# A change to a kernel

A Trainium2 kernel in Tile. Each change is traced through the code before it is run; then its result is given, and at the end why.

## The inputs

From the reference program:

~~~python
D_MODEL = 1024
BATCH = 1
SEQ = 2048
DEPTH = 2
CHUNK = 64
MIX_WIDTH = D_MODEL
ATT_HEADS = 8
ATT_HEAD_DIM = 64
ATT_WIDTH = ATT_HEADS * ATT_HEAD_DIM
LEFT_CHUNKS = 8
BAND = (LEFT_CHUNKS + 1) * CHUNK
REL_CLIP = 256
RET_HEADS = 4
RET_HEAD_DIM = 128
RET_WIDTH = RET_HEADS * RET_HEAD_DIM
SPLIT_WIDTHS = (ATT_WIDTH, ATT_WIDTH, ATT_WIDTH, ATT_WIDTH,
                RET_WIDTH, RET_WIDTH, RET_WIDTH, RET_WIDTH)
IN_WIDTH = sum(SPLIT_WIDTHS)
EPS = 1e-6
ROPE_BASE = 10000.0
NEG_INF = -1e30
kernel_name = "hybrid_chunked_attn_retention"
_drawn_inputs = setup_inputs
def setup_inputs(seed: int = 0) -> dict:
    key = jax.random.key(seed)
    kx, kg, ki, ko, kb, kf = jax.random.split(key, 6)
    x = jax.random.normal(kx, (BATCH, SEQ, D_MODEL), jnp.float32)
    positions = jnp.arange(SEQ, dtype=jnp.int32)
    norm_gain = 1.0 + 0.02 * jax.random.normal(kg, (DEPTH, D_MODEL), jnp.float32)
    w_in = jax.random.normal(ki, (DEPTH, D_MODEL, IN_WIDTH), jnp.float32) * D_MODEL ** -0.5
    w_out = jax.random.normal(ko, (DEPTH, MIX_WIDTH, D_MODEL), jnp.float32) * MIX_WIDTH ** -0.5
    rel_bias = 0.1 * jax.random.normal(kb, (DEPTH, ATT_HEADS, 2 * REL_CLIP + 1), jnp.float32)
    final_gain = 1.0 + 0.02 * jax.random.normal(kf, (D_MODEL,), jnp.float32)
    return {"x": x, "positions": positions, "norm_gain": norm_gain, "w_in": w_in,
            "w_out": w_out, "rel_bias": rel_bias, "final_gain": final_gain}
def setup_inputs(seed=0):
    import zlib
    import numpy as np
    out = dict(_drawn_inputs(seed))
    spreads = {}
    factors = {'rel_bias': 8.0, 'final_gain': 2.703}
    for name, (base, spread) in spreads.items():
        noise = np.random.default_rng([zlib.crc32(name.encode()), seed]).standard_normal(out[name].shape)
        drawn = base * np.exp(spread * noise) if base else spread * noise
        out[name] = __import__('jax').numpy.asarray(drawn.astype(out[name].dtype))
    for name, factor in factors.items():
        out[name] = (out[name] * factor).astype(out[name].dtype)
    return out
~~~

## The kernel

This version passes the check below. Parts that the changes do not touch are left out, as marked.

~~~python
from contextlib import ExitStack
import concourse.bass as bass
import concourse.tile as tile
from concourse import mybir
from concourse.masks import make_identity
from concourse._compat import with_exitstack
F16 = mybir.dt.float16
BF16 = mybir.dt.bfloat16
F32 = mybir.dt.float32
I32 = mybir.dt.int32
AF = mybir.ActivationFunctionType
ALU = mybir.AluOpType
AX = mybir.AxisListType
PSUM = bass.MemoryType.PSUM
DRAM = bass.MemoryType.DRAM
P = 128
EPS = 1e-6
HALF_PI = 1.5707963267948966
RELW = 767
NEG = -1e20
LN_PSC = 10 * 0.6931471805599453
@with_exitstack
def hybrid_trunk(ctx: ExitStack, tc: tile.TileContext, x, pos, gain, gcol, w_in, w_out, rel, fgain,
                 invf, dmask, dcol, out):
    nc = tc.nc
    SEQ, D = x.shape
    DEPTH = w_in.shape[0]
    KT = D // P
    NT = SEQ // P
    NS = SEQ // 512
    NSW = 4
    act, dve, pool, pe, sp = nc.scalar, nc.vector, nc.gpsimd, nc.tensor, nc.sync
    E = mybir.EngineType
    ctx.enter_context(tc.manual_schedule(engines={E.PE, E.Activation, E.DVE, E.Pool}))
    cp = ctx.enter_context(tc.tile_pool(name="cp", bufs=1))
    b1 = ctx.enter_context(tc.tile_pool(name="b1", bufs=1))
    b2 = ctx.enter_context(tc.tile_pool(name="b2", bufs=2))
    b3 = ctx.enter_context(tc.tile_pool(name="b3", bufs=3))
    hp = ctx.enter_context(tc.tile_pool(name="hp", bufs=NS))
    w4 = ctx.enter_context(tc.tile_pool(name="w4", bufs=3))
    gp = ctx.enter_context(tc.tile_pool(name="gp", bufs=5))
    dp = ctx.enter_context(tc.tile_pool(name="dp", bufs=1, space=DRAM))
    psD = ctx.enter_context(tc.tile_pool(name="psD", bufs=3, space=PSUM))
    psS = ctx.enter_context(tc.tile_pool(name="psS", bufs=1, space=PSUM))
    psR = ctx.enter_context(tc.tile_pool(name="psR", bufs=3, space=PSUM))
    warm = cp.tile([P, 1], F32, tag="warm", name="warm")
    pool.memset(warm, 0.0)
    act.activation(warm, warm, AF.Sin)
    ones = cp.tile([P, 1], BF16, tag="ones", name="ones")
    pool.memset(ones, 1.0)
    ident = cp.tile([P, P], F32, tag="ident", name="ident")
    make_identity(nc, ident)
    mhalf = cp.tile([P, 1], F32, tag="mhalf", name="mhalf")
    pool.memset(mhalf, -0.5)
    lnp = cp.tile([P, 1], F32, tag="lnp", name="lnp")
    pool.memset(lnp, LN_PSC)
    invf_sb = cp.tile([P, 1], F32, tag="invf", name="invf_sb")
    gsb = cp.tile([P, DEPTH * KT], F32, tag="gsb", name="gsb")
    dcs = cp.tile([P, 12], F32, tag="dcs", name="dcs")
    rdc = cp.tile([P, 4], F32, tag="rdc", name="rdc")
    y_d = [dp.tile([P, D], F32, tag=f"y_d{t}", name=f"y_d{t}") for t in range(NT)]
    x_d = [dp.tile([P, D], F32, tag=f"x_d{t}", name=f"x_d{t}") for t in range(NT)]
    tab_d = [dp.tile([P, 2, 512], F32, tag=f"tab{n}", name=f"tab{n}") for n in range(NS)]
    TWO_PI = 6.283185307179586
    P1 = TWO_PI * 4096.0
    PA, PB, PC, PD = 25600.0, 134.0, 1.921875, 84.0 / 16384.0
    PE_ = P1 - PA - PB - PC - PD
    QA = 6.28125
    QB = round((TWO_PI - QA) * 2.0 ** 21) / 2.0 ** 21
    QC = TWO_PI - QA - QB
    MAGIC = 12582912.0
    PI_CL = 3.14159250259399414
    def tables(n, wk):
        ang, r, k2, k = (wk[:, i * 256:(i + 1) * 256] for i in range(4))
        pi = k2.bitcast(I32)
        for hf in range(2):
            o = n * 512 + hf * 256
            sp.dma_start(pi[hf * 64:(hf + 1) * 64, :], pos[None, o:o + 256].to_broadcast([64, 256]))
        yield
        def mulsub(dst, kk, c):
            dve.scalar_tensor_tensor(out=dst, in0=kk, scalar=-c, in1=dst, op0=ALU.mult, op1=ALU.add)
        def rnd(dst, src, mul):
            dve.tensor_scalar(dst, src, mul, MAGIC, op0=ALU.mult, op1=ALU.add)
            dve.tensor_scalar(dst, dst, -MAGIC, None, op0=ALU.add)
        dve.tensor_copy(ang, pi)
        dve.tensor_scalar(ang, ang, invf_sb[:, 0:1], None, op0=ALU.mult)
        yield
        rnd(k, ang, 1.0 / P1)
        yield
        for c in (PA, PB, PC):
            mulsub(ang, k, c)
            yield
        dve.tensor_scalar(k2, k, -(PD + PE_), None, op0=ALU.mult)
        dve.tensor_tensor(k2, k2, ang, op=ALU.add)
        yield
        rnd(k2, k2, 1.0 / TWO_PI)
        yield
        for kk, c in ((k2, QA), (k, PD), (k2, QB), (k, PE_), (k2, QC)):
            mulsub(ang, kk, c)
            yield
        dve.tensor_scalar(ang, ang, PI_CL, -PI_CL, op0=ALU.min, op1=ALU.max)
        dve.tensor_scalar(k, ang, HALF_PI, -TWO_PI, op0=ALU.is_gt, op1=ALU.mult)
        yield
        dve.tensor_tensor(k, k, ang, op=ALU.add)
        dve.tensor_scalar(k, k, HALF_PI, PI_CL, op0=ALU.add, op1=ALU.min)
        yield
        act.activation(r, ang, AF.Sin)
        act.activation(k2, k, AF.Sin)
        yield
        dve.tensor_scalar(ang, r, -1.0, None, op0=ALU.mult)
        yield
        parts = wk[:, 0:768].rearrange("p (a c) -> p a c", c=256)
        for h in range(2):
            for hf in range(2):
                sp.dma_start(tab_d[n][h * 64:h * 64 + 64, :, hf * 256:hf * 256 + 256],
                             parts[hf * 64:hf * 64 + 64, h:3:2 - h])
        tab_done.add(n)
        yield
    TAB_STEPS = 19
    class St:
        pass
    def norm_scale(sq, nm, ig=None, k=14):
        e = b2.tile([P, 1], I32, tag="p2e", name=f"e{nm}")
        s = b2.tile([P, 1], I32, tag="p2s", name=f"s{nm}", bufs=8)
        i = b2.tile([P, 1], I32, tag="p2i", name=f"i{nm}", bufs=12)
        dve.tensor_scalar(e, sq.bitcast(I32), 24, 23, op0=ALU.logical_shift_right, op1=ALU.logical_shift_left)
        dve.tensor_scalar(s, e, -1.0, float((190 + k) << 23), op0=ALU.mult, op1=ALU.add)
        dve.tensor_scalar(i, e, float((64 - k) << 23), None, op0=ALU.add)
        if ig is not None:
            dve.tensor_tensor(i.bitcast(F32), i.bitcast(F32), ig, op=ALU.mult)
        return s.bitcast(F32), i.bitcast(F32)
    gains = {}
    def gain_load(l):
        g = gains[l]
        g.b = cp.tile([P, D], F32, tag="gb", name=f"gb{l}")
        sp.dma_start(g.b, gain[l:l + 1, :].to_broadcast([P, D]))
    def gain_scale(l):
        g = gains[l] = St()
        small = lambda tag, w=1, t=F32: b2.tile([P, w], t, tag=tag, name=f"{tag}{l}", bufs=1)
        m, gk = small("gsq", KT), small("gsk", KT)
        ss, i2, e2 = small("gss"), small("gs2", 1, I32), small("gs3", 1, I32)
        raw = gsb[:, l * KT:(l + 1) * KT]
        dve.tensor_tensor_reduce(out=m, in0=raw, in1=raw, scale=1.0, scalar=0.0, op0=ALU.mult, op1=ALU.add, accum_out=ss)
        mb = lowp(ss, f"g{l}")
        yield
        s_, i_ = norm_scale(allsum(mb, f"g{l}", 2.0 ** -60), f"g{l}", None, -1)
        g.i = b2.tile([P, 1], F32, tag="gi", name=f"gi{l}")
        dve.tensor_copy(g.i, i_)
        dve.tensor_scalar(gk, raw, s_[:, 0:1], None, op0=ALU.mult)
        dve.tensor_tensor(gk, gk, gk, op=ALU.mult)
        dve.tensor_tensor(gk, gk, gk, op=ALU.mult)
        dve.tensor_tensor_reduce(out=m, in0=gk, in1=gk, scale=1.0, scalar=0.0, op0=ALU.mult, op1=ALU.add, accum_out=ss)
        mb = lowp(ss, f"h{l}")
        yield
        m2 = allsum(mb, f"h{l}", 2.0 ** -60)
        dve.tensor_scalar(e2, m2.bitcast(I32), 23, None, op0=ALU.logical_shift_right)
        dve.tensor_scalar(e2, e2, 9.0, None, op0=ALU.add)
        dve.tensor_scalar(e2, e2, 3, 23, op0=ALU.logical_shift_right, op1=ALU.logical_shift_left)
        dve.tensor_scalar(i2, e2, float(111 << 23), None, op0=ALU.add)
        g.m = b2.tile([P, 1], F32, tag="gm", name=f"gm{l}")
        g.e = b2.tile([P, 1], F32, tag="ge", name=f"ge{l}")
        dve.tensor_tensor(g.i, g.i, i2.bitcast(F32), op=ALU.mult)
        dve.scalar_tensor_tensor(out=g.m, in0=g.i, scalar=2.0 ** -20 / D, in1=g.i, op0=ALU.mult, op1=ALU.mult)
        dve.scalar_tensor_tensor(out=g.e, in0=g.i, scalar=2.0 ** -20 * EPS, in1=g.i, op0=ALU.mult, op1=ALU.mult)
        yield
    def mul_cols(tag, a, b, c, nm, bufs=3):
        t_ = b2.tile([P, 1], F32, tag=tag, name=f"{tag}{nm}", bufs=bufs)
        act.activation(t_, a, AF.Copy, scale=c)
        if b is not None:
            act.activation(t_, t_, AF.Copy, scale=b[:, 0:1])
        return t_
    hT = {}
    ring = {}
    def squares(xt, nm, junk):
        ss = b2.tile([P, 1], F32, tag="ss", name=f"ss{nm}", bufs=4)
        act.activation(junk, xt, AF.Square, accum_out=ss)
        return ss
    def rms_of(ss, m, e, nm):
        dve.tensor_scalar(ss, ss, m, e, op0=ALU.mult, op1=ALU.add)
        rs = b2.tile([P, 1], F32, tag="rs", name=f"rs{nm}", bufs=4)
        pool.tensor_tensor(rs, ss, mhalf, op=ALU.pow)
        return rs
    def hT_of(l, n):
        if (l, n) not in hT:
            h_ = hp.tile([P, 2 * KT, 512], F16, tag="hT", name=f"hT{l}_{n}")
            hT[l, n] = (h_[:, 0:KT], h_[:, KT:2 * KT], h_)
        return hT[l, n]
    def halves_of(rows):
        return rows[:, 0:D], rows[:, D:2 * D], rows
    def row_pair(nm):
        return halves_of(b2.tile([P, 2560], F16, tag="spq", name=f"rw{nm}")[:, 0:2 * D])
    def rows_hi(rows, xt, s_=None):
        act.activation(rows[0], xt, AF.Copy, scale=1.0 if s_ is None else s_[:, 0:1])
    def rows_lo(rows, xt, s_=None):
        if s_ is None:
            dve.tensor_tensor(rows[1], xt, rows[0], op=ALU.subtract)
        else:
            dve.scalar_tensor_tensor(out=rows[1], in0=xt, scalar=s_[:, 0:1], in1=rows[0], op0=ALU.mult, op1=ALU.subtract)
    def transpose_rows(rows, dst):
        sp.dma_start_transpose(out=dst, in_=rows[2])
    def cols_of(l, t):
        return tuple(h_[:, :, t % 4 * P:(t % 4 + 1) * P] for h_ in hT_of(l, t // 4))
    class Tok:
        def __init__(self, t, xt, rows):
            self.t, self.x, self.rows, self.nm = t, xt, rows, f"n0_{t}"
            self.hh, self.hl, self.h = cols_of(0, t)
        def sq(self):
            self.ss = b2.tile([P, 1], F32, tag="ss", name=f"ss{self.nm}", bufs=4)
            act.activation(self.hh, self.x.rearrange("p (k c) -> p k c", c=P), AF.Square, accum_out=self.ss)
        def rs(self):
            self.r = rms_of(self.ss, gains[0].m, gains[0].e, self.nm)
        def mul(self):
            dve.scalar_tensor_tensor(out=self.x, in0=self.x, scalar=self.r[:, 0:1], in1=gains[0].b, op0=ALU.mult,
                                     op1=ALU.mult)
        def tr(self):
            self.pt = []
            for h in range(2):
                pt = psR.tile([P, KT // 2, P], F32, tag="small", name=f"pt{self.nm}_{h}")
                for kt in range(KT // 2):
                    c = (h * KT // 2 + kt) * P
                    pe.transpose(pt[:, kt, :], self.x[:, c:c + P], ident)
                self.pt.append(pt)
        def hi(self):
            if self.rows is not None:
                self.rw = halves_of(self.rows)
                act.activation(self.rw[0], self.x, AF.Copy)
                return
            for h in range(2):
                act.activation(self.hh[:, h * KT // 2:(h + 1) * KT // 2, :], self.pt[h], AF.Copy)
        def lo(self):
            if self.rows is not None:
                dve.tensor_tensor(self.rw[1], self.x, self.rw[0], op=ALU.subtract)
                return
            for h in range(2):
                ks = slice(h * KT // 2, (h + 1) * KT // 2)
                dve.tensor_tensor(self.hl[:, ks, :], self.pt[h], self.hh[:, ks, :], op=ALU.subtract)
        def dma(self):
            transpose_rows(self.rw, self.h)
    TSEC = (0, 1, 4, 5)
    VSEC = (2, 6, 3, 7)
    def load_sec(src, nm, halves=False):
        v = src.rearrange("(k p) c -> p k c", p=P)
        if not halves:
            st = w4.tile([P, KT, P], F32, tag="w4", name=f"st{nm}")
            sp.dma_start(st, v)
            return [(st, 0, KT)]
        h = KT // 2
        st = [b2.tile([P, 3 - i, 512], F16, tag=("rot2", "rot3")[i], name=f"st{nm}_{i}") for i in range(2)]
        st = [t_[:, 0:2].rearrange("p a c -> p (a c)").bitcast(F32).rearrange("p (k c) -> p k c", c=P) for t_ in st]
        for i in range(2):
            sp.dma_start(st[i], v[:, i * h:(i + 1) * h, :])
        return [(st[i], i * h, (i + 1) * h) for i in range(2)]
    keep = lambda i: i
    def sumsq(sts, nm, dst):
        m1 = b2.tile([P, len(sts)], F32, tag="m1", name=f"m1{nm}", bufs=4)
        for i, (st, k0, k1) in enumerate(sts):
            act.activation(st if dst is None else dst[:, k0:k1, :], st, AF.Square, accum_out=m1[:, i:i + 1])
        if len(sts) == 2:
            dve.tensor_tensor(m1[:, 0:1], m1[:, 0:1], m1[:, 1:2], op=ALU.add)
        return m1[:, 0:1]
    def lowp(m1, nm):
        mb = b2.tile([P, 1], BF16, tag="mb", name=f"mb{nm}", bufs=4)
        dve.tensor_copy(mb, m1)
        return mb
    def allsum(mb, nm, lo=2.0 ** -60, ps=None):
        if ps is None:
            ps = psR.tile([P, 512], F32, tag="small", name=f"ms{nm}")
        pe.matmul(ps[:, 0:1], ones.to_broadcast([P, P]), mb, start=True, stop=True)
        m2 = b2.tile([P, 1], F32, tag="m2", name=f"m2{nm}")
        dve.tensor_scalar(m2, ps[:, 0:1], lo, None, op0=ALU.max)
        return m2
    def convert(sts, dh, dl, s_):
        for (st, k0, k1) in sts:
            act.activation(dh[:, k0:k1, :], st, AF.Copy, scale=s_[:, 0:1])
        yield
        for (st, k0, k1) in sts:
            dve.scalar_tensor_tensor(out=dl[:, k0:k1, :], in0=st, scalar=s_[:, 0:1], in1=dh[:, k0:k1, :],
                                     op0=ALU.mult, op1=ALU.subtract)
        yield
# ... lines 280 to 282 left out
    def T_units(g, iv, nm, j):
        if j == 1:
            g.c = mul_cols("c", iv[0], iv[1], 2.0 ** 9, nm)
            g.nc = mul_cols("nc", g.c, None, -1.0, nm)
            g.ci = b2.tile([P, 1], F32, tag="ci", name=f"ci{nm}", bufs=3)
            dve.reciprocal(g.ci, g.c)
        if j == 3:
            g.qk = mul_cols("qk", iv[2], iv[3], 1.0, nm)
            dve.tensor_scalar(g.msk, g.msk, g.rd, 2.0 ** (-7 - g.s), op0=ALU.mult, op1=ALU.mult)
    class Sections:
        def __init__(self, l, s, g, halves=False):
            g.msk = b2.tile([P, P], F32, tag="msk", name=f"msk{l}_{s}")
            sp.dma_start(g.msk, dmask[:, s, :])
            g.rd, g.s = rdc[:, s:s + 1], s
            self.l, self.s, self.g, self.halves = l, s, g, halves
            self.nm = f"T{l}_{s}"
            self.sts, self.sq, self.iv, self.sv = [], [None] * 4, [None] * 4, [None] * 4
            g.h = b3.tile([P, 4, KT, P], F16, tag="wh", name=f"wh{self.nm}")
            g.l = b3.tile([P, 4, KT, P], F16, tag="wl", name=f"wl{self.nm}")
        def load(self, j):
            o = TSEC[j] * 512 + self.s * P
            self.sts.append(load_sec(w_in[self.l, :, o:o + P], f"{self.nm}{j}", self.halves))
        def square(self, j):
            nm = f"{self.nm}{j}"
            self.sq[j] = lowp(sumsq(self.sts[j], nm, self.g.h[:, j]), nm)
        def scale(self, j):
            nm = f"{self.nm}{j}"
            self.sv[j], self.iv[j] = norm_scale(allsum(self.sq[j], nm), nm, gains[self.l].i)
        def split(self, j):
            g, iv, nm = self.g, self.iv, self.nm
            yield from convert(self.sts[j], g.h[:, j], g.l[:, j], self.sv[j])
            g.tdone = j + 1
            T_units(g, iv, nm, j)
# ... lines 316 to 344 left out
    def prep_V(l, s, g):
        nm = f"V{l}_{s}"
        g.vh = b3.tile([P, KT, 512], F16, tag="wh", name=f"wh{nm}")
        g.vl = b3.tile([P, KT, 512], F16, tag="wl", name=f"wl{nm}")
        c0 = s * P
        sts = []
        def ld(j):
            o = VSEC[j] * 512 + c0
            sts.append(load_sec(w_in[l, :, o:o + P], f"{nm}{j}"))
        def sq(j):
            return sumsq(sts[j], f"{nm}{j}", g.vh[:, :, j * P:(j + 1) * P])
        def cv(j, s_):
            return convert(sts[j], g.vh[:, :, j * P:(j + 1) * P], g.vl[:, :, j * P:(j + 1) * P], s_)
        def rest(k):
            for _ in range(k):
                yield
# ... lines 361 to 389 left out
    def prep_V_next(l, g):
        nm = f"V{l}_0"
# ... lines 392 to 394 left out
        for j in (2, 3):
            st = b2.tile([P, KT, P], F32, tag="q", name=f"st{nm}{j}")
# ... lines 397 to 399 left out
        g.vh = b3.tile([P, KT, 512], F16, tag="wh", name=f"wh{nm}")
        g.vl = b3.tile([P, KT, 512], F16, tag="wl", name=f"wl{nm}")
# ... lines 402 to 416 left out
    def prep_Omax(l, go):
        nm = f"O{l}"
        mm = b2.tile([P, 1], F32, tag="omax", name=f"omax{nm}")
# ... lines 420 to 434 left out
        go.os = b2.tile([P, 1], F32, tag="o_s", name=f"o_s{l}")
        go.oi = b2.tile([P, 1], F32, tag="o_i", name=f"o_i{l}")
# ... lines 437 to 439 left out
    def prep_O(l, c, g, go):
        nm = f"O{l}_{c}"
        g.vh = b3.tile([P, KT, 512], F16, tag="wh", name=f"wh{nm}")
        g.vl = b3.tile([P, KT, 512], F16, tag="wl", name=f"wl{nm}")
        sts = [load_sec(w_out[l, :, c * 512:c * 512 + P], f"{nm}0")]
        yield
        for j in range(4):
            if j < 3:
                o = c * 512 + (j + 1) * P
                sts.append(load_sec(w_out[l, :, o:o + P], f"{nm}{j + 1}"))
            yield from convert(sts[j], g.vh[:, :, j * P:(j + 1) * P], g.vl[:, :, j * P:(j + 1) * P], go.os)
    toep = {}
    NH = 4 * 2 * DEPTH
    rel_d = dp.tile([NH, RELW + 1], F32, tag="rel_d", name="rel_d")
    def rel_reverse():
        c8 = (RELW + 1) // P
        rl = b2.tile([P, D], F32, tag="q", name="rl")
        rt = b1.tile([P, c8, NH], F32, tag="dT", name="rt")
        anti = b1.tile([P, KT, P], F16, tag="ktok", name="anti").rearrange("p k c -> p (k c)").bitcast(F32)[:, 0:P]
# ... lines 459 to 464 left out
        ps = psR.tile([P, c8, NH], F32, tag="small", name="rlt")
# ... lines 466 to 469 left out
        for hf in range(2):
            pr = psR.tile([P, c8 // 2, P], F32, tag="small", name=f"rlr{hf}")
# ... lines 472 to 477 left out
    def bias_scratch(l, s):
        for hh in range(2):
            h = 2 * s + hh
            d = dp.tile([P * RELW], F32, tag=f"toep{h % 4}", name=f"toep{l}_{h}")
            i = sp.dma_start(d.rearrange("(p w) -> p w", w=RELW),
                             rel_d[l * 8 + h:l * 8 + h + 1, 1:RELW + 1].to_broadcast([P, RELW]))
            if (l, s) != (0, 0):
                tc.keep_in_program_order(i)
            toep[l, h] = d
        yield
    def bias_tiles(l, s, g):
        g.bias = []
        for hh in range(2):
            h = 2 * s + hh
            bt = b3.tile([P, 640], F32, tag="bias", name=f"bias{l}_{h}")
            sp.dma_start(bt, toep[l, h][127:127 + P * (RELW - 1)].rearrange("(p w) -> p w", w=RELW - 1)[:, 0:640])
            yield
            pool.memset(bt[64:128, 0:64], NEG)
            pool.memset(bt[0:64, 576:640], NEG)
            act.activation(bt, bt, AF.Copy, scale=g.ci[:, 0:1])
            g.bias.append(bt)
            yield
    pipe = []
    def flow(k=0):
        if len(pipe) > k:
            pipe.pop(0)()
    deferred = []
    def later(k, fn):
        deferred.append([k, fn])
    def tick():
        due = []
        for d in deferred:
            d[0] -= 1
            if d[0] <= 0:
                due.append(d)
        for d in due:
            deferred.remove(d)
            d[1]()
    def dense_T(l, s, n, g, st):
        hh, hl, _ = hT[l, n]
        nm = f"{l}_{s}_{n}"
        st.tab = b1.tile([P, 2, 512], F32, tag="tab", name=f"tab{nm}")
        def tab_load():
            while n not in tab_done:
                pull(1)
            sp.dma_start(st.tab, tab_d[n])
        first = (l, s, n) == (0, 0, 0)
        def soon(fn):
            if first:
                fn()
            else:
                later(1, fn)
        def evacuate(j, ps):
            if j == 0:
                st.q = b2.tile([P, 2, 2, 512], F16, tag="q", name=f"q{nm}")
                st.qk = b1.tile([P, 2, 2, 512], F16, tag="qk", name=f"qk{nm}")
                qq = st.qk[:, 0]
                act.activation(qq[:, 0, :], ps, AF.Copy, scale=2.0 ** -16)
                def q_rest():
                    dve.scalar_tensor_tensor(out=qq[:, 1, :], in0=ps, scalar=2.0 ** -16, in1=qq[:, 0, :], op0=ALU.mult,
                                             op1=ALU.subtract)
                    for hx in range(2):
                        for half in range(2):
                            sp.dma_start(st.q[half * 64:half * 64 + 64, hx], qq[hx * 64:hx * 64 + 64])
                soon(q_rest)
            elif j == 1:
                st.k = b3.tile([P, 2, 512], F16, tag="k", name=f"k{nm}")
                kk = st.qk[:, 1]
                act.activation(kk[:, 0, :], ps, AF.Copy, scale=2.0 ** -16)
                def k_rest():
                    dve.scalar_tensor_tensor(out=kk[:, 1, :], in0=ps, scalar=2.0 ** -16, in1=kk[:, 0, :], op0=ALU.mult,
                                             op1=ALU.subtract)
                    for half in range(2):
                        for hx in range(2):
                            sp.dma_start(st.k[half * 64:half * 64 + 64, hx], kk[hx * 64:hx * 64 + 64, half])
                soon(k_rest)
            else:
                w = 5 - j
                rot = b2.tile([P, w, 512], F16, tag=f"rot{j}", name=f"rot{nm}_{j}")
                f32 = lambda t_: t_.rearrange("p a c -> p (a c)").bitcast(F32)
                if j == 2:
                    st.tmp = b1.tile([P, 2, 2, 512], F16, tag="qk", name=f"tmp{nm}")
# ... lines 560 to 563 left out
                def swap(rot=rot, raw=raw, j=j):
# ... lines 565 to 567 left out
                    def turned(out_, x_, y_, op):
                        return lambda: dve.tensor_tensor(out_, x_, y_, op=op)
                    def upper():
                        act.activation(rot[:, 0], raw, AF.Copy)
                    def lower():
                        dve.tensor_tensor(rot[:, 1], raw, rot[:, 0], op=ALU.subtract)
                    def third():
                        act.activation(rot[:, 2], rot[:, 0], AF.Copy, scale=2.0 ** -11)
                    def tokens():
                        st.kt = b1.tile([P, KT, P], F16, tag="ktok", name=f"kt{nm}")
                        sp.dma_start_transpose(out=st.kt, in_=rot.rearrange("p a c -> p (a c)"))
# ... lines 579 to 596 left out
        if first:
            ps = [psD.tile([P, 512], F32, tag="dense", name=f"dT{nm}_{j}") for j in range(2)]
            for (j, a) in ((0, 0), (0, 1), (0, 2), (1, 0), (1, 1), (1, 2), (0, 3), (1, 3)):
                cs = slice(a * P, (a + 1) * P)
                m = 0
                for (w_, h_) in ((g.h, hh), (g.h, hl), (g.l, hh)):
                    for kt in range(KT):
                        pe.matmul(ps[j][:, cs], w_[:, j, kt, :], h_[:, kt, cs], start=(m == 0), stop=(m == 23))
                        m += 1
                yield
            for j in range(2):
                evacuate(j, ps[j])
                yield
        second = (l, s) == (0, 0) and n > 0
        if second:
            ps = [psD.tile([P, 512], F32, tag="dense", name=f"dT{nm}_{j}") for j in range(2)]
            m = 0
            for (j, a) in ((j, a) for a in range(4) for j in range(2)):
                while g.tdone <= j:
                    pull(1)
                cs = slice(a * P, (a + 1) * P)
                for i, (w_, h_) in enumerate((w_, h_) for (w_, h_) in ((g.h, hh), (g.l, hh), (g.h, hl)) for kt in range(KT)):
                    kt = i % KT
                    pe.matmul(ps[j][:, cs], w_[:, j, kt, :], h_[:, kt, cs], start=(i == 0), stop=(i == 23))
                    m += 1
                    if m % 32 == 0 and m < 192:
                        yield
                if a == 3:
                    evacuate(j, ps[j])
            yield
        for j in range(2 if first or second else 0, 4):
            if j == 2 and not first:
                tab_load()
            if first:
                ps = psR.tile([P, 512], F32, tag="small", name=f"dT{nm}_{j}")
            else:
                ps = psD.tile([P, 512], F32, tag="dense", name=f"dT{nm}_{j}")
            while g.tdone <= j:
                pull(1)
            m = 0
            terms = ((g.h, hh), (g.l, hh), (g.h, hl))
            order = [(kt, w) for w in terms for kt in range(KT)] if j == 0 else [(kt, w) for kt in range(KT) for w in terms]
            for kt, (w_, h_) in order:
                pe.matmul(ps, w_[:, j, kt, :], h_[:, kt, :], start=(m == 0), stop=(m == 23))
                m += 1
                if m in (8, 16) or (m == 24 and first):
                    yield
            evacuate(j, ps)
            yield
    def dense_V(l, s, n, g, st):
        hh, hl, _ = hT[l, n]
        nm = f"{l}_{s}_{n}"
        st.v = b3.tile([P, 4, 2, 129], F16, tag="v", name=f"v{nm}")
        pool.memset(st.v[:, :, :, 64:65], 1.0)
        st.rv, st.g = [], []
        while g.vdone < 4:
            pull(1)
        for a in range(4):
            ps = psD.tile([P, 512], F32, tag="dense", name=f"dV{nm}_{a}")
            m = 0
            terms = ((g.vh, hh), (g.vh, hl), (g.vl, hh))
            for kt, (w_, h_) in ([(kt, w) for w in terms for kt in range(KT)] if a == 0 else
                                 [(kt, w) for kt in range(KT) for w in terms]):
                pe.matmul(ps, h_[:, kt, a * P:(a + 1) * P], w_[:, kt, :], start=(m == 0), stop=(m == 23))
                m += 1
                if m in (8, 16):
                    yield
            rv = gp.tile([P, 3, P], F16, tag="rv", name=f"rv{nm}_{a}")
            gt = gp.tile([P, 256], F32, tag="gt", name=f"gt{nm}_{a}")
            pv_ = ps[:, 0:P].rearrange("p (h d) -> p h d", h=2)
            vh_ = st.v[:, a, :, 0:64]
            act.activation(vh_, pv_, AF.Copy, scale=2.0 ** -16)
            act.activation(gt, ps[:, 256:512], AF.Tanh, scale=g.ugh[:, 0:1])
            act.activation(rv[:, 0], ps[:, P:256], AF.Copy, scale=g.urv[:, 0:1])
            act.activation(rv[:, 2], rv[:, 0], AF.Copy, scale=2.0 ** -11)
            def rests(a=a, ps=ps, pv_=pv_, vh_=vh_, rv=rv, gt=gt):
                dve.scalar_tensor_tensor(out=st.v[:, a, :, 65:129], in0=pv_, scalar=2.0 ** -16, in1=vh_,
                                         op0=ALU.mult, op1=ALU.subtract)
                dve.scalar_tensor_tensor(out=rv[:, 1], in0=ps[:, P:256], scalar=g.urv[:, 0:1], in1=rv[:, 0],
                                         op0=ALU.mult, op1=ALU.subtract)
                dve.scalar_tensor_tensor(out=gt, in0=gt, scalar=1.0, in1=ps[:, 256:512], op0=ALU.add, op1=ALU.mult)
            later(1, rests)
            st.rv.append(rv)
            st.g.append(gt)
            yield
    def attention(l, s, n, g, st, prev, nxt):
        units = []
        for a in range(4):
            for hx in range(2):
                units.append((a, hx))
        left = [2] * 4
        def finished(a):
            left[a] -= 1
            if left[a] == 0:
                t = 4 * n + a
                sp.dma_start(y_d[t].rearrange("p (a s c) -> p a s c", a=2, c=P)[:, :, s],
                             st.g[a].rearrange("p (a c) -> p a c", a=2))
        def qk(a, hx):
            u = St()
            u.a, u.hx = a, hx
            u.nm = f"{l}_{s}_{n}_{a}_{hx}"
            u.nb = nb = min(5, 4 * n + a + 1)
            u.w = w = nb * P
            u.kts = [(st if t // 4 == n else prev, t % 4) for t in range(4 * n + a + 1 - nb, 4 * n + a + 1)]
            S = psS.tile([P, 1024], F32, tag="S", name=f"S{u.nm}")
            cs = slice(a * P, (a + 1) * P)
            cuts = sorted({0, nb} | {j for j in range(nb) if u.kts[j] == (st, 0) or j == 4})
            for j0, j1 in zip(cuts, cuts[1:]):
                q_, a_ = u.kts[j0]
                k_ = q_.k[:, hx, a_ * P:(a_ + j1 - j0) * P]
                o = S[:, j0 * P:j1 * P]
                pe.matmul(o, st.q[:, hx, 0, cs], k_, start=True, stop=False)
                pe.matmul(o, st.q[:, hx, 1, cs], k_, start=False, stop=True)
            spq = b2.tile([P, 2560], F16, tag="spq", name=f"spq{u.nm}")
            v, pq = spq[:, 0:1280].bitcast(F32)[:, 0:w], spq[:, 1280:2560]
            m = b2.tile([P, 1], F32, tag="mq", name=f"mq{u.nm}")
            dve.tensor_tensor_reduce(out=v, in0=S[:, 0:w], in1=g.bias[hx][:, 640 - w:640], scale=g.nc[:, 0:1],
                                     scalar=3.0e38, op0=ALU.add, op1=ALU.min, accum_out=m)
            pool.tensor_tensor(m, m, lnp, op=ALU.add)
            act.activation(v, v, AF.Exp, bias=m[:, 0:1], scale=-1.0)
            act.activation(pq[:, 0:w], v, AF.Copy)
            pool.tensor_tensor(pq[:, w:2 * w], v, pq[:, 0:w], op=ALU.subtract)
            u.p = b2.tile([P, 10, P], F16, tag="pT", name=f"pT{u.nm}")[:, 0:2 * nb, :]
            later(1, lambda: sp.dma_start_transpose(out=u.p, in_=pq[:, 0:2 * w]))
            return u
        def pv(u):
            if u.hx == 0:
                ring["o"] = psR.tile([P, 4, P], F32, tag="small", name=f"o{u.nm}")
            o2 = ring["o"]
            o = o2[:, u.hx]
            for b, (q_, a_) in enumerate(u.kts):
                v_ = q_.v[:, a_, u.hx, :]
                pe.matmul(o[:, 0:65], u.p[:, b, :], v_[:, 0:65], start=(b == 0), stop=False)
                pe.matmul(o[:, 0:64], u.p[:, b, :], v_[:, 65:129], start=False, stop=False)
                pe.matmul(o[:, 0:65], u.p[:, u.nb + b, :], v_[:, 0:65], start=False, stop=(b == u.nb - 1))
            if u.hx == 0:
                return
            def out_():
                rl = b2.tile([P, 2], F32, tag="rl", name=f"rl{u.nm}")
                dve.reciprocal(rl, o2[:, 0:2, 64])
                dve.tensor_scalar(rl, rl, g.ka[:, 0:1], None, op0=ALU.mult)
                for hx in range(2):
                    y = st.g[u.a][:, hx * 64:hx * 64 + 64]
                    dve.scalar_tensor_tensor(out=y, in0=o2[:, hx, 0:64], scalar=rl[:, hx:hx + 1], in1=y, op0=ALU.mult,
                                             op1=ALU.mult)
                finished(u.a)
            later(1, out_)
        ret = retention(l, s, n, g, st, finished)
        for i, (a, hx) in enumerate(units):
            flow(1)
            u = qk(a, hx)
            yield
            if hx == 1:
                if a < 3:
                    decayed(l, s, n, g, st, a + 1)
                elif nxt is not None:
                    decayed(*nxt, 0)
            yield
            if hx == 1:
                next(ret, None)
            elif a == 0 and (l, s, n) == (0, 0, 0):
                decayed(l, s, n, g, st, 0)
            pipe.append(lambda u=u: pv(u))
            yield
    def products(out_, pairs):
        for i, (w_, m_) in enumerate(pairs):
            pe.matmul(out_, w_, m_, start=(i == 0), stop=(i + 1 == len(pairs)))
    def upper_of(dst, src):
        act.activation(dst[:, 0], src, AF.Copy, scale=2.0 ** -11)
    def rest_of(dst, src):
        dve.scalar_tensor_tensor(out=dst[:, 1], in0=dst[:, 0], scalar=-2.0 ** 11, in1=src, op0=ALU.mult, op1=ALU.add)
    def decayed(l, s, n, g, st, a):
        nm = f"{l}_{s}_{4 * n + a}"
        cs = slice(a * P, (a + 1) * P)
        ring["rr"] = psR.tile([P, 512], F32, tag="small", name=f"r1{nm}")
        r1 = ring["rr"][:, 3 * P:4 * P]
        products(r1, [(st.rk[:, i, cs], st.rq[:, j, cs]) for i, j in ((0, 0), (0, 1), (1, 0))])
        def upper():
            st.dT = b1.tile([P, 2, P], F16, tag="dT", name=f"dT{nm}")
            upper_of(st.dT, r1)
        later(1, lambda: dve.tensor_tensor(r1, r1, g.msk, op=ALU.mult))
        later(2, upper)
        later(3, lambda: rest_of(st.dT, r1))
    def retention(l, s, n, g, st, finished):
        for a in range(4):
            t = 4 * n + a
            nm = f"{l}_{s}_{t}"
            cs = slice(a * P, (a + 1) * P)
            last = t == NT - 1
            dT = st.dT
            r2 = ring.pop("rr", None)
            if r2 is None:
                r2 = psR.tile([P, 512], F32, tag="small", name=f"r2{nm}")
            rv = st.rv[a]
            terms = [(dT[:, 0], rv[:, 0]), (dT[:, 0], rv[:, 1])]
            if t > 0:
                sh = ring["halves"]
                terms += [(st.rq[:, 0, cs], sh[:, 0]), (st.rq[:, 1, cs], sh[:, 0]), (st.rq[:, 2, cs], sh[:, 1])]
            products(r2[:, 0:P], terms + [(dT[:, 1], rv[:, 2])])
            if not last:
                kh, kl = st.kt[:, a, :], st.kt[:, 4 + a, :]
                products(r2[:, P:2 * P], [(kh, rv[:, 0]), (kh, rv[:, 1]), (kl, rv[:, 0])])
                if t == 0:
                    ring["state"] = b1.tile([P, P], F32, tag="state", name=f"state{nm}")
                ns = ring["state"]
                sh = ring["halves"] = b1.tile([P, 2, P], F16, tag="sh", name=f"sh{nm}")
                def add(r2=r2, ns=ns, t=t):
                    if t > 0:
                        dve.scalar_tensor_tensor(out=ns, in0=r2[:, P:2 * P], scalar=2.0 ** (-7 - s), in1=ns,
                                                 op0=ALU.mult, op1=ALU.add)
                    else:
                        dve.tensor_scalar(ns, r2[:, P:2 * P], 2.0 ** (-7 - s), None, op0=ALU.mult)
                later(1, add)
                later(2, lambda sh=sh, ns=ns: upper_of(sh, ns))
                later(4, lambda sh=sh, ns=ns: rest_of(sh, ns))
                later(5, lambda ns=ns: act.activation(ns, ns, AF.Copy, scale=(1.0 - 2.0 ** (-5 - s)) ** P))
            ss = b2.tile([P, 1], F32, tag="rss", name=f"rss{nm}")
            def root(ss=ss):
                dve.tensor_scalar(ss, ss, g.ra[:, 0:1], g.re[:, 0:1], op0=ALU.mult, op1=ALU.add)
                pool.tensor_tensor(ss, ss, mhalf, op=ALU.pow)
            def fin(t=t, a=a, r2=r2, ss=ss, nm=nm):
                y = st.g[a][:, P:256]
                dve.scalar_tensor_tensor(out=y, in0=r2[:, 0:P], scalar=ss[:, 0:1], in1=y, op0=ALU.mult, op1=ALU.mult)
                finished(a)
            later(2, lambda r2=r2, ss=ss: act.activation(r2[:, 2 * P:3 * P], r2[:, 0:P], AF.Square,
                                                         accum_out=ss))
            later(3, root)
            later(4, fin)
            yield
    def y_load(l, t):
        u = St()
        u.nm = f"y{l}_{t}"
        u.t = t
        if t < 8:
            u.y = w4.tile([P, D], F32, tag="w4", name=f"yy{u.nm}")
        else:
            u.y = b2.tile([P, D], F32, tag="q", name=f"yy{u.nm}")
        sp.dma_start(u.y, y_d[t])
        return u
    def x_load(l, u):
        if l + 1 == DEPTH or u.t < 12:
            f = (hT[l, 0] if l + 1 == DEPTH else hT_of(l + 1, NS - 1))[u.t // 2 % 2].rearrange("p k c -> p (k c)").bitcast(F32)
            u.x = f[:, u.t % 2 * D:(u.t % 2 + 1) * D]
        else:
            u.x = w4.tile([P, D], F32, tag="w4", name=f"xx{u.nm}")
        sp.dma_start(u.x, x[u.t * P:(u.t + 1) * P, :] if l == 0 else x_d[u.t])
    def y_squares(u):
        u.m = b2.tile([P, 1], F32, tag="ym", name=f"ym{u.nm}")
        u.rows = row_pair(u.nm)
        act.activation(u.rows[0], u.y, AF.Square, accum_out=u.m)
    def y_scale(u, go):
        dve.tensor_scalar(u.m, u.m, 2.0 ** -100, None, op0=ALU.max)
        u.sy, iy = norm_scale(u.m, u.nm)
        u.sc = b2.tile([P, 1], F32, tag="osc", name=f"osc{u.nm}", bufs=4)
        dve.tensor_tensor(u.sc, iy, go.oi, op=ALU.mult)
    def y_turn(u):
        if u.t + 1 == NT:
            u.h, u.lo = (b2.tile([P, 10, P], F16, tag="pT", name=f"y{c}{u.nm}")[:, 0:KT, :] for c in "hl")
            sp.dma_start_transpose(out=u.h, in_=u.rows[0])
            sp.dma_start_transpose(out=u.lo, in_=u.rows[1])
        else:
            yT = b1.tile([P, 2 * KT, P], F16, tag=("tab", "qk")[u.t % 2], name=f"yT{u.nm}")
            u.h, u.lo = yT[:, 0:KT], yT[:, KT:2 * KT]
            transpose_rows(u.rows, yT)
    def final(t, xt, at):
        def sq():
            return squares(xt, f"f{t}", psS.tile([P, D], F32, tag="S", name=f"fj{t}"))
        def mul(rs):
            keep(dve.scalar_tensor_tensor(out=xt, in0=xt, scalar=rs[:, 0:1], in1=ring["fg"], op0=ALU.mult, op1=ALU.mult))
            sp.dma_start(out[t * P:(t + 1) * P, :], xt)
        r = []
        at(2, lambda: r.append(sq()))
        at(3, lambda: r.append(rms_of(r[0], 1.0 / D, EPS, f"f{t}")))
        at(5, lambda: mul(r[1]))
    def residual(l, t, xt, at, rows, on_pe):
        hh, hl, hboth = cols_of(l, t)
        nm = f"n{l}_{t}"
        u = St()
        def sq():
            u.ss = squares(xt.rearrange("p (k c) -> p k c", c=P), nm, hh)
        def root():
            u.rs = rms_of(u.ss, gains[l].m, gains[l].e, nm)
        def mul():
            u.x = xt if on_pe or rows is not None else psS.tile([P, D], F32, tag="S", name=f"xn{nm}")
            dve.scalar_tensor_tensor(out=u.x, in0=xt, scalar=u.rs[:, 0:1], in1=gains[l].b, op0=ALU.mult, op1=ALU.mult)
        def turn():
            u.p = psS.tile([P, KT, P], F32, tag="S", name=f"pt{nm}")
            for kt in range(KT):
                pe.transpose(u.p[:, kt, :], xt[:, kt * P:(kt + 1) * P], ident)
        def upper():
            if on_pe:
                act.activation(hh, u.p, AF.Copy)
            else:
                u.rows = halves_of(rows) if rows is not None else row_pair(nm)
                rows_hi(u.rows, u.x)
        def lower():
            if on_pe:
                dve.tensor_tensor(hl, u.p, hh, op=ALU.subtract)
            else:
                rows_lo(u.rows, u.x)
        at(2, sq)
        at(3, root)
        if on_pe:
            at(5, mul)
            at(7, turn)
            at(8, upper)
            at(9, lower)
        else:
            at(4, mul)
            at(5, upper)
            at(6, lower)
            at(7, lambda: transpose_rows(u.rows, hboth))
    def final_half(t, xt, c):
        lo, hi = xt[:, 0:512], xt[:, 512:1024]
        junk = psS.tile([P, D], F32, tag="S", name=f"fj{t}_{c}")
        ss = b2.tile([P, 1], F32, tag="ss", name=f"ssf{t}_{c}", bufs=4)
        act.activation(junk[:, 0:512], (lo, hi)[c], AF.Square, accum_out=ss)
        if c == 0:
            dve.tensor_scalar(ss, ss, 1.0 / D, EPS, op0=ALU.mult, op1=ALU.add)
            ring["fss"] = ss
            pool.tensor_tensor(lo, lo, ring["fg"][:, 0:512], op=ALU.mult)
            return
        dve.scalar_tensor_tensor(out=ss, in0=ss, scalar=1.0 / D, in1=ring["fss"], op0=ALU.mult, op1=ALU.add)
        rs = b2.tile([P, 1], F32, tag="rs", name=f"rsf{t}", bufs=4)
        pool.tensor_tensor(rs, ss, mhalf, op=ALU.pow)
        dve.scalar_tensor_tensor(out=hi, in0=hi, scalar=rs[:, 0:1], in1=ring["fg"][:, 512:1024], op0=ALU.mult,
                                 op1=ALU.mult)
        act.activation(lo, lo, AF.Copy, scale=rs[:, 0:1])
        sp.dma_start(out[t * P:(t + 1) * P, :], xt)
    def wout_first(l, go, us):
        us.append(y_load(l, 0))
        x_load(l, us[0])
        us.append(y_load(l, 1))
        u, v = us
        for fns in ((), (lambda: y_squares(u),), (lambda: y_scale(u, go),), (lambda: rows_hi(u.rows, u.y, u.sy),),
                    (lambda: rows_lo(u.rows, u.y, u.sy), lambda: y_squares(v)), (lambda: y_turn(u), lambda: y_scale(v, go)),
                    (lambda: rows_hi(v.rows, v.y, v.sy),), (lambda: rows_lo(v.rows, v.y, v.sy),)):
            yield
            for fn in fns:
                fn()
        yield
    def wout(l, go, gc, us, wT=None):
        end = l + 1 == DEPTH
        halves = [(t, c) for t in range(NT) for c in range(2)]
        if not end:
            halves[-3], halves[-2] = halves[-2], halves[-3]
        events = {}
        for r in range(6 * NT):
            T, i = divmod(r, 6)
            t, c = halves[r // 3]
            u = us[t]
            if ring["att_done"] and i % 3 == 1:
                flow()
            for fn in events.pop(r, ()):
                fn()
            hurry = T + 3 == NT and not end
            if i == 0 and 0 < T < NT - 1 and (end or T + 2 < NT):
                rows_lo(us[T + 1].rows, us[T + 1].y, us[T + 1].sy)
            if (i == 1 and T + 1 < NT and (end or T + 2 < NT)) or (i == 5 and hurry):
                y_turn(us[T + 1 if i == 1 else T + 2])
            if i == 0 and T + 2 < NT:
                us.append(y_load(l, T + 2))
            if i == 1 and T + 1 < NT:
# ... lines 960 to 970 left out
            if i % 3 == 0:
                ps = psD.tile([P, 512], F32, tag="dense", name=f"dO{l}_{t}_{c}")
# ... lines 973 to 995 left out
    def push(gen, steps):
        bg.append([gen, steps])
    def pull(k):
        for _ in range(k):
            while bg:
                try:
                    next(bg[0][0])
                    bg[0][1] -= 1
                    break
                except StopIteration:
                    bg.pop(0)
    def drain(gen):
        for _ in gen:
            pass
    groups = {}
    def grp(l, s):
        if (l, s) not in groups:
            groups[l, s] = Grp()
        return groups[l, s]
    def run(gen, att, thirds):
        left = thirds
        for _ in gen:
            tick()
            if att[0] is not None and next(att[0], att) is att:
                att[0] = None
            ring["att_done"] = att[0] is None
            todo = sum(max(b[1], 0) for b in bg)
            if todo == 0 and bg:
# ... lines 1024 to 1027 left out
    def norms_from_input(ts, spaces, tab):
        def load(k):
            u = us[k]
            u.x = spaces[k] if spaces else w4.tile([P, D], F32, tag="w4", name=f"xin{u.t}")
            sp.dma_start(u.x, x[u.t * P:(u.t + 1) * P, :])
        def sq(k):
            u = us[k]
            u.h = cols_of(0, u.t)
            u.ss = squares(u.x.rearrange("p (k c) -> p k c", c=P), u.nm, u.h[0])
        def root(k):
            us[k].rs = rms_of(us[k].ss, gains[0].m, gains[0].e, us[k].nm)
        def mul(k):
            u = us[k]
            dve.scalar_tensor_tensor(out=u.x, in0=u.x, scalar=u.rs[:, 0:1], in1=gains[0].b, op0=ALU.mult, op1=ALU.mult)
        def hi(k):
            us[k].rows = row_pair(us[k].nm)
            rows_hi(us[k].rows, us[k].x)
        def lo(k):
            rows_lo(us[k].rows, us[k].x)
        def dma(k):
            transpose_rows(us[k].rows, us[k].h[2])
# ... lines 1049 to 1067 left out
    xa = b3.tile([P, 2, D], F32, tag="wh", name="xa")
    xb = b3.tile([P, 2, D], F32, tag="wl", name="xb")
# ... lines 1070 to 1075 left out
    def x_in(t):
        sp.dma_start(xs0[t], x[t * P:(t + 1) * P, :])
    def go_on(*gens):
        for g_ in gens:
            next(g_, None)
    class Scales:
        used = 0
        def __init__(self, nm, w):
            self.nm, self.w = nm, w
            self.m = b2.tile([P, 2], F32, tag="qm", name=f"m1{nm}", bufs=5)[:, 0:w]
        def sq(self, k, src, dst):
            act.activation(dst, src, AF.Square, accum_out=self.m[:, k:k + 1])
        def lp(self):
            self.mb = b2.tile([P, 2], BF16, tag="qb", name=f"mb{self.nm}")[:, 0:self.w]
            dve.tensor_copy(self.mb, self.m)
        def sc(self):
# ... lines 1092 to 1095 left out
            if w == 2 and nm == "V2":
                ps_, w = b2.tile([P, 1], F32, tag="m2", name=f"m2s{nm}"), 1
                dve.tensor_reduce(ps_, ps, axis=AX.X, op=ALU.add)
                ps = ps_
            m2, e, s_, i_ = (b2.tile([P, 2], (F32, I32, I32, I32)[i], tag=f"q{i}", name=f"sc{i}{nm}",
                                     bufs=(2, 1, 4, 5)[i])[:, 0:w] for i in range(4))
            dve.tensor_scalar(m2, ps, 2.0 ** -60, None, op0=ALU.max)
            dve.tensor_scalar(e, m2.bitcast(I32), 24, 23, op0=ALU.logical_shift_right, op1=ALU.logical_shift_left)
# ... lines 1104 to 1112 left out
    W = Sections(0, 0, g00, False)
# ... lines 1114 to 1117 left out
    t0 = tables(0, b2.tile([P, 2560], F16, tag="spq", name="wk").bitcast(F32)[:, 0:1024])
# ... lines 1119 to 1139 left out
    ms0 = psS.tile([P, D], F32, tag="S", name="ms0")
# ... lines 1141 to 1143 left out
    g00.vh = b3.tile([P, KT, 512], F16, tag="wh", name="whV0_0")
    g00.vl = b3.tile([P, KT, 512], F16, tag="wl", name="wlV0_0")
# ... lines 1146 to 1148 left out
    of = {"W0": ("W0", 0), "W1": ("W1", 0), "W2": ("W2", 0), "W3": ("W2", 1),
          "V0": ("V0", 0), "V1": ("V0", 1), "V2": ("V2", 0), "V3": ("V2", 1)}
    def parts(n):
        j = int(n[1])
        if n[0] == "W":
            return W.sts[j][0][0], g00.h[:, j], g00.l[:, j]
        return vst[j], g00.vh[:, :, j * P:(j + 1) * P], g00.vl[:, :, j * P:(j + 1) * P]
    def scale_of(n):
        sc, k = of[n]
        return scs[sc].s[min(k, len(scs[sc].s) - 1)]
    def sec_sq(n):
        scs[of[n][0]].sq(of[n][1], parts(n)[0], parts(n)[1])
    def sec_hi(n):
        act.activation(parts(n)[1], parts(n)[0], AF.Copy, scale=scale_of(n))
    def sec_lo(n):
        dve.scalar_tensor_tensor(out=parts(n)[2], in0=parts(n)[0], scalar=scale_of(n), in1=parts(n)[1],
                                 op0=ALU.mult, op1=ALU.subtract)
    g00.tdone = 4
    def T_un():
        dve.reciprocal(rdc, dcs[:, 0:4])
        for j in (2, 3, 1):
            T_units(g00, [scs["W0"].i[0], scs["W1"].i[0]] + scs["W2"].i, "T0_0", j)
    vu = []
    def V_un():
        if not vu:
            vu.append(V_units(0, 0, g00, scs["V0"].i + scs["V2"].i, "V0_0"))
        next(vu[0])
# ... lines 1176 to 1186 left out
    def do(names):
        for nm in names.split():
            steps[nm]()
    def rounds(lists):
        for names in lists:
            do(names)
            yield
# ... lines 1194 to 1201 left out
    for l in range(DEPTH):
        gO = [Grp(), Grp()]
        go = Grp()
        for s in range(NSW):
            g = grp(l, s)
            for n in range(NS):
# ... lines 1208 to 1250 left out
                if first:
                    sp_order.__exit__(None, None, None)
                if att[0] is not None:
                    drain(att[0])
                m = n + 1 if n + 1 < NS else 0
# ... lines 1256 to 1262 left out
        if l + 1 == DEPTH:
            ring["fg"] = b3.tile([P, D], F32, tag="wh", name="fg")
            sp.dma_start(ring["fg"], fgain.to_broadcast([P, D]))
        wT = Sections(l + 1, 0, grp(l + 1, 0), True) if l + 1 < DEPTH else None
        wo = wout(l, go, gO, us, wT)
        def rounds_of(k):
            run((next(wo) for _ in range(k)), att, k)
# ... lines 1270 to 1318 left out
def kernel(**inputs):
# ... lines 1320 to 1326 left out
    for name, a in arrays_of(inputs).items():
        arrays[f"in_{name}_dram"] = a
        args.append(nc.dram_tensor(f"in_{name}_dram", a.shape, _mybir.dt.from_np(a.dtype), kind="ExternalInput").ap())
    shape = arrays["in_x_dram"].shape
    args.append(nc.dram_tensor("out_0_dram", shape, _mybir.dt.from_np(_np.dtype("float32")), kind="ExternalOutput").ap())
# ... lines 1332 to 1336 left out
~~~

## The check

Each version is built for the chip and then run in the instruction-level simulator with its race detector on. The run must end, and the outputs must be finite and agree with the reference within bounds. A version can fail by a data race, a semaphore race, a deadlock, NaN or inf, wrong values, a read of memory that it has not written, or a refusal by the build. The simulator fills memory that was never written with NaN and refuses most reads of bytes that still belong to an earlier tile. Tile gives a tile its slot at its first write; tiles of one tag take their slots in the order in which the code first writes them, while other ready work may be reordered; a deadlock over slots is found when the kernel is built.

## Change 1, to the kernel above

~~~diff
--- before.py
+++ after.py
@@ -768,8 +768,7 @@
     def decayed(l, s, n, g, st, a):
         nm = f"{l}_{s}_{4 * n + a}"
         cs = slice(a * P, (a + 1) * P)
-        ring["rr"] = psR.tile([P, 512], F32, tag="small", name=f"r1{nm}")
-        r1 = ring["rr"][:, 3 * P:4 * P]
+        r1 = psR.tile([P, 512], F32, tag="small", name=f"r1{nm}")[:, 0:P]
         products(r1, [(st.rk[:, i, cs], st.rq[:, j, cs]) for i, j in ((0, 0), (0, 1), (1, 0))])
         def upper():
             st.dT = b1.tile([P, 2, P], F16, tag="dT", name=f"dT{nm}")
@@ -784,9 +783,7 @@
             cs = slice(a * P, (a + 1) * P)
             last = t == NT - 1
             dT = st.dT
-            r2 = ring.pop("rr", None)
-            if r2 is None:
-                r2 = psR.tile([P, 512], F32, tag="small", name=f"r2{nm}")
+            r2 = psR.tile([P, 512], F32, tag="small", name=f"r2{nm}")
             rv = st.rv[a]
             terms = [(dT[:, 0], rv[:, 0]), (dT[:, 0], rv[:, 1])]
             if t > 0:
~~~

### Trace

1. The diff, hunk by hunk.
- Hunk 1, `decayed`: `ring["rr"]` disappears. `r1` becomes columns 0:128 of its own psR "small" tile instead of columns 384:512 of a shared one.
- Hunk 2, `retention`: `ring.pop("rr", None)` and its fallback disappear. `r2` is always a fresh psR "small" tile. psR has `bufs=3`, and each [P, 512] F32 tile is one 2 KiB bank.

2. Names and shapes. `r1` is [128,128] F32, and its 128x128 products cover it before the `dve.tensor_tensor(r1, r1, g.msk...)`. `r2` still writes 0:P and P:2P before reading them, and 2P:3P only takes the output of the Square. No printed line still reads `ring["rr"]`. The operands remain legal: PE writes PSUM, and DVE and ACT read it.

3. Space: psD 3 banks, psS one [P,1024] F32 tile of 2 banks, psR 3 banks. That is 8 of 8, unchanged, so there is no build refusal over space.

4. Accumulation bits. The Trainium skill on PSUM says that a first matmul clears the bits of its whole bank and quadrants. `r1` and `r2` now sit in separate banks. Inside `r2` the output group ends before the state group starts, as before. No partial sum is cut.

5. Which tile did retention pop before? Unit (a,1) calls `decayed(l, s, n, g, st, a + 1)` one yield before `next(ret, None)`. So `retention(a)` took the bank of `r1(a+1)`, and one bank served both. The old demand was therefore one "rr" plus one "o".

6. New lifetimes, counted in `run` slots, where each slot runs `tick()` and then `next(att[0], att)`. Unit k has slots 3k+1 to 3k+3. `flow(1)` leaves one entry, so pv of unit k is issued in unit k+2. Take a=0, with unit (0,1) in slots 4, 5, 6.
- Slot 5: `r1(1)` is first written.
- Slot 6: the multiply runs in the tick, then `r2(0)` is first written.
- Slot 7: `upper` and `add` run in the tick, then pv(0,0) allocates `o(0)`.
- Slot 8: the tick issues `rest_of`, the last reader of `r1(1)`, and the Square on `r2`.
- Slot 10: `fin` is the last reader of `r2(0)`; pv(0,1) follows.
- Slot 11: `out_` ends `o(0)`, then `decayed(2)` takes a bank.

The middle trip a=1 is the same six slots later. For a=3, `decayed(*nxt, 0)` takes the role of `r1`, or is skipped when nxt is None.

7. Do these three kinds alone exceed three slots? In slot 7 the live set is `r1(1)`, `r2(0)`, `o(0)`, exactly three. From slot 8 it is two. The first chunk's extra `r1(0)` ends in the tick of slot 6, before `r2(0)`. The attention chain alone closes, and `o(a)` always finds a bank.

8. Who else takes "small" while attention runs? `allsum` does: `ps = psR.tile([P, 512], F32, tag="small"...)` unless a caller hands it `ps`. `Sections.scale` calls `allsum(self.sq[j], nm)` without one, and `gain_scale` does likewise. Background generators reach it through `pull`. In `run`, `todo` is computed after the attention step, and `dense_T` and `dense_V` also pull. The old peak of two left a bank for it in every slot.

9. What happens if `allsum` is issued in slot 7, 13 or 19 after pv? All three banks are held. Its matmul needs `r1` released by `rest_of` (DVE, next tick), `r2` by `fin` (DVE, three ticks on) or `o` by `out_` (DVE, four ticks on). PE, ACT, DVE and Pool are under `manual_schedule`, so `allsum`'s own `dve.tensor_scalar(m2, ps[:, 0:1], ...)` stands before those readers on DVE. That instruction waits on the matmul, and the matmul waits on a reader behind it: a cycle.

10. Does one land there? The exact rounds of prep_T, prep_V and the pull counts in `run` are left out. Printed code gives 24 slots per chunk against 24 yields of dense work, so about one slot in six is fully occupied. Several scale calls recur for most of the eight (l, s) groups, so avoiding every such slot would need a regular alignment that no printed line supplies.

11. Weighing: values, bits, shapes and ordering hold, since Tile tracks both new tiles. The remaining fault is slot starvation, with `allsum` as a fourth claimant in the slot after `o` is taken. It would be found at build as a deadlock. The forecast is a deadlock, with the uncertainty lying in the unseen pull schedule.

Verdict before the run: it deadlocks (chance of passing: 36 in 100).

### Result

The version deadlocked.

~~~text
DeadlockException: Deadlock detected!
Tile msk0_2_4312 (needed by I-4313, InstDMACopy from kernel.py::295) is waiting for a slot of tag 'msk' of pool 'b2' (bufs=2); all of that tag's slots are held by msk0_0_152, msk0_1_2684.
Tile hT1_3_11578 (needed by I-11579, InstDMACopy from kernel.py::839) is waiting for a slot of tag 'hT' of pool 'hp' (bufs=4); all of that tag's slots are held by hT0_0_148, hT0_1_181, hT0_2_150, hT0_3_149.
Tile tab0_1_0_3542 (needed by I-3729, InstDMACopy from kernel.py::523) is waiting for a slot of tag 'tab' of pool 'b1' (bufs=1); all of that tag's slots are held by tab0_0_3_2617.
Tile stV0_12_3443 (needed by I-3444, InstDMACopy from kernel.py::245) is waiting for a slot of tag 'w4' of pool 'w4' (bufs=3); all of that tag's slots are held by stT0_13_3015, stV0_10_3231, stV0_11_3233.
Tile msT0_13_3199 (needed by I-3200, InstMatmult from kernel.py::268) is waiting for a slot of tag 'small' of pool 'psR' (bufs=3); all of that tag's slots are held by o0_0_2_1_0_3168, r10_0_10_3119, r20_0_9_3139.
If the tiles on a line above must be live at the same time, raise bufs= for their tag or give some of them another tag.
  line 1329, in kernel: with _tile.TileContext(nc) as tc:
~~~

## Trying a fix

Step 9 found it, at its slot 13: `msT0_13_3199`, `allsum`'s bank for section 3 of `T0_1`, waits while `o0_0_2_1_0_3168`, `r10_0_10_3119` and `r20_0_9_3139` hold all three "small" slots. A repair must end `r1` before `pv` claims `o`.

~~~diff
--- before.py
+++ after.py
@@ -776,5 +776,5 @@
         later(1, lambda: dve.tensor_tensor(r1, r1, g.msk, op=ALU.mult))
         later(2, upper)
-        later(3, lambda: rest_of(st.dT, r1))
+        later(2, lambda: rest_of(st.dT, r1))
     def retention(l, s, n, g, st, finished):
         for a in range(4):
~~~

`rest_of` now follows `upper` in the same tick, so `r1` ends in slot 7 before `pv` takes `o`. The pairs are then `r1` with `r2`, and `r2` with `o`: two banks, leaving one for `allsum`. Values and space stay the same. `upper` still comes after `retention` has read the old `dT`. The risk is an unprinted user of "small" that needs two banks in slot 6, where two are now held instead of one. Chance of passing: 88 in 100.

The patched version passed the check.

The pass confirms that ending `r1` one tick earlier cures the fault; both new tiles stay, and the patched version was not run on a chip. It gives up the tick between `upper` and `rest_of`. "A repair must end `r1`" is too narrow: `allsum` also accepts a caller's `ps`. "Two are now held instead of one" fits only the kernel before the change; the failing version already held two in slot 6.

## Why change 1 failed

Tiles of a tag share its `bufs` slots, as the message shows, and under `manual_schedule` a listed engine keeps the order of the code. So a short-lived background tile needs a slot whose release does not stand behind its own reader. Before the change, `ring["rr"]` let `r1(a+1)` and `r2(a)` use one bank, which left one for `allsum`.

On a chip. The build stops while the instructions are being ordered, so no program exists and nothing reaches a chip.

On a chip. The build stops while the instructions are being ordered, so no program exists and nothing reaches a chip.

The trace in hindsight. Steps 6 to 9 decided it and hold: three live tiles after `pv`, then `allsum` as the fourth claimant. The deadlock came on the middle trip, a=1, which step 6 placed six slots later.

Step 10 rested on left-out lines; the result settles that doubt, since a `scale` call did land there. Step 9's cycle on DVE is not spelled out by the message, which names holders and the waiting matmul. The patched version passes with only `rest_of` moved a tick earlier, which agrees with step 9.

To carry over. When a change splits a shared tile in two under a manual schedule, count the live tiles of that tag slot by slot, including background users such as `allsum`, whose reader may stand ahead of the readers that free the held slots.
